# A change to a kernel

A Trainium2 kernel in raw Bass. Each change is traced through the code before it is run; then its result is given, and at the end why.

## The inputs

From the reference program:

~~~python
D_MODEL = 2048
BATCH = 1
SEQ = 1024
DEPTH = 1
DEC_BATCH = 1
DEC_SEQ = 32
PAST_LEN = 512
CHUNK = 64
HEAD_DIM = 64
MIX_WIDTH = D_MODEL
N_HEADS_TOTAL = MIX_WIDTH // HEAD_DIM
H_A = 3 * N_HEADS_TOTAL // 8
H_B = 3 * N_HEADS_TOTAL // 8
H_B_KV = H_B // 3
H_C = N_HEADS_TOTAL - H_A - H_B
W_A = H_A * HEAD_DIM
W_B = H_B * HEAD_DIM
KV_B = H_B_KV * HEAD_DIM
W_C = H_C * HEAD_DIM
SB_BLOCK = 128
WINDOW = 128
B_PREV_CHUNKS = WINDOW // CHUNK
C_PREV_CHUNKS = 8
C_REACH = C_PREV_CHUNKS * CHUNK
REL_CLIP = 128
NORM_EPS = 1e-6
MASK_VALUE = -1e30
SPLIT_SIZES = (W_A, W_A, W_A, W_A, W_B, KV_B, KV_B, W_B, W_C, W_C, W_C, W_C)
D_IN = sum(SPLIT_SIZES)
kernel_name = 'hybrid_streaming_sb_swa_chunkband_step'
_drawn_inputs = setup_inputs
def setup_inputs(seed: int = 0) -> dict:
    key = jax.random.key(seed)
    ks = jax.random.split(key, 14)
    lb, lc = min(WINDOW, PAST_LEN), min(C_REACH, PAST_LEN)
    f32 = jnp.float32
    return {
        'x_prompt': jax.random.normal(ks[0], (BATCH, SEQ, D_MODEL), f32),
        'x_sample': jax.random.normal(ks[1], (DEC_BATCH, DEC_SEQ, D_MODEL), f32),
        'cache_a_k': jax.random.normal(ks[2], (DEPTH, DEC_BATCH, PAST_LEN, H_A, HEAD_DIM), f32),
        'cache_a_v': jax.random.normal(ks[3], (DEPTH, DEC_BATCH, PAST_LEN, H_A, HEAD_DIM), f32),
        'cache_b_k': jax.random.normal(ks[4], (DEPTH, DEC_BATCH, lb, H_B_KV, HEAD_DIM), f32),
        'cache_b_v': jax.random.normal(ks[5], (DEPTH, DEC_BATCH, lb, H_B_KV, HEAD_DIM), f32),
        'cache_c_k': jax.random.normal(ks[6], (DEPTH, DEC_BATCH, lc, H_C, HEAD_DIM), f32),
        'cache_c_v': jax.random.normal(ks[7], (DEPTH, DEC_BATCH, lc, H_C, HEAD_DIM), f32),
        'norm_pre': 1.0 + 0.1 * jax.random.normal(ks[8], (DEPTH, D_MODEL), f32),
        'norm_post': 1.0 + 0.1 * jax.random.normal(ks[9], (DEPTH, D_MODEL), f32),
        'w_in': jax.random.normal(ks[10], (DEPTH, D_MODEL, D_IN), f32) * D_MODEL ** -0.5,
        'w_out': jax.random.normal(ks[11], (DEPTH, MIX_WIDTH, D_MODEL), f32) * MIX_WIDTH ** -0.5,
        'attn_sinks': 0.5 * jax.random.normal(ks[12], (DEPTH, H_B), f32),
        'rel_bias': 0.1 * jax.random.normal(ks[13], (DEPTH, H_C, 2 * REL_CLIP + 1), f32),
    }
def setup_inputs(seed=0):
    import zlib
    import numpy as np
    out = dict(_drawn_inputs(seed))
    spreads = {}
    factors = {'attn_sinks': 6.947, 'rel_bias': 7.318}
    for name, (base, spread) in spreads.items():
        noise = np.random.default_rng([zlib.crc32(name.encode()), seed]).standard_normal(out[name].shape)
        drawn = base * np.exp(spread * noise) if base else spread * noise
        out[name] = jnp.asarray(drawn.astype(out[name].dtype))
    for name, factor in factors.items():
        out[name] = (out[name] * factor).astype(out[name].dtype)
    return out
~~~

## The kernel

This version passes the check below. Parts that the changes do not touch are left out, as marked.

~~~python
from contextlib import ExitStack
import concourse.bass as bass
import numpy as np
from concourse import mybir
F32, F32R, BF16 = mybir.dt.float32, mybir.dt.float32r, mybir.dt.bfloat16
ALU, ACT, AX = mybir.AluOpType, mybir.ActivationFunctionType, mybir.AxisListType
P = 128
D = 2048
KT = D // P
SEQ, DEC, PAST = 1024, 32, 512
TOK = SEQ + DEC
GROUPS = 3
# ... lines 13 to 29 left out
PIECE = 512
RING = 4
# ... lines 32 to 143 left out
def act_plan():
# ... lines 145 to 158 left out
    for pos in range(4):
        plan += [(out_piece_at(pos) + 3.4, "out_hi", 0, pos), (mixed_at(LOAD_OF[KORD[pos]]) + 2.6 + 0.6 * pos, "mixed_hi", 0, pos)]
# ... lines 161 to 170 left out
def dve_plan():
# ... lines 172 to 177 left out
            if kind == "a":
                plan += [(s + 1.2, "cap", u, i), (s + 2.3, "stick", u, i)]
            else:
                plan += [(s + 0.35 * pace(u, i), "biased", u, i), (s + pace(u, i), "normed", u, i)]
        if kind != "a":
            plan.append((START[u][0] + 0.1, "bias", u, 0))
        plan += [(gate_at(u) - 0.1 + 1.2 * n, "gate", u, n) for n in range(3)]
        if kind != "b":
            plan += [(group_end_at(u, k) + 0.6, "mix", u, k) for k in range(3)]
        else:
            plan.append((max(unit_end_at(u), gate_at(u) + 2.3) + 0.9, "mix", u, 0))
    for pos in range(4):
        plan += [(out_piece_at(pos) + 4.2, "out_lo", 0, pos), (mixed_at(LOAD_OF[KORD[pos]]) + 3.4 + 0.6 * pos, "mixed_lo", 0, pos)]
    return sorted(plan, key=lambda e: e[0])
def sp_plan():
    plan = [(piece_at(T, q), "piece", T, q) for T in range(1, TILES) for q in range(4)]
    for u in range(NU):
        if NEW_KV[u]:
            plan += [(TURNS["keys", u] + 1.6, "store_keys", u, 0), (TURNS["values", u] + 1.6, "store_values", u, 0),
                     (TURNS["rows", u] + 1.4, "store_rows", u, 0),
                     (SLOT[u] + 3.0, "cache_keys", u, 0), (SLOT[u] + 4.0, "cache_values", u, 0)]
        if UNITS[u][0] != "a":
            plan.append((bias_at(u), "bias", u, 0))
        plan.append((max(unit_end_at(u), gate_at(u) + 2.3) + 1.6, "store_mixed", u, 0))
    plan += [(out_piece_at(pos), "out_piece", 0, pos) for pos in range(4)]
    plan += [(mixed_at(n), "load_mixed", 0, n) for n in range(len(MIXED_LOADS))]
    return sorted(plan, key=lambda e: e[0])
KORD = [0, 1, 2, 3, 4, 5, 6, 7, 8, 12, 13, 14, 15, 9, 10, 11]
MIXED_LOADS = ((0, 1), (1, 4), (4, 8), (8, 9), (12, 16), (9, 10), (10, 12))
# ... lines 207 to 213 stand in the diff
TILES_BEFORE = [sum(len(TOKSETS[g]) for g, _ in CHUNKS[:c]) for c in range(len(CHUNKS) + 1)]
def build(nc, x_prompt, x_sample, cache_a_k, cache_a_v, cache_b_k, cache_b_v, cache_c_k, cache_c_v,
          norm_pre, norm_post, w_in, w_out, attn_sinks, rel_bias, alibi,
          y_prompt, y_sample, ak_p, av_p, ak_s, av_s, bk_p, bv_p, bk_s, bv_s, ck_p, cv_p, ck_s, cv_s):
    ctx = ExitStack()
    with ctx:
        ORIGIN, FLOATS = 16512, 53060
        ctx.enter_context(nc.sbuf_tensor("whole", [P, FLOATS], F32))
        at = [0]
        def place(name, shape, dt, floats, offset=None):
            if offset is None:
                offset = at[0]
                at[0] += floats
                assert at[0] <= FLOATS, at[0]
            return nc.alloc_sbuf_tensor_at(name, shape, dt, offset=ORIGIN + 4 * offset)
        def sem(name):
            return ctx.enter_context(nc.semaphore(name))
        ACT_N = KT * TOK
        act_hi_t = place("act_hi", [P, ACT_N + P - DEC], F32R, ACT_N + P - DEC)
        act_lo_t = place("act_lo", [P, ACT_N + P - DEC], F32R, ACT_N + P - DEC)
        act_hi = act_hi_t[:, 0:ACT_N].rearrange("p (k t) -> p k t", k=KT)
        act_lo = act_lo_t[:, 0:ACT_N].rearrange("p (k t) -> p k t", k=KT)
        res_hi = place("res_hi", [P, KT, TOK], F32, 0, 0)
        res_lo = place("res_lo", [P, KT, TOK], F32, 0, ACT_N + P - DEC)
        ring0 = at[0]
        w_raw = place("w_raw", [P, RING, PIECE], F32, RING * PIECE)
        w_lo = place("w_lo", [P, RING, PIECE], F32R, 0, ring0)
        w_hi = place("w_hi", [P, RING, PIECE], F32R, RING * PIECE)
        mask_c = place("mask_c", [P, 512], F32, 512)
# ... lines 243 to 283 left out
        def bank(b, n=512, r=P, c=0):
            return ps[0:r, 512 * b + c:512 * b + c + n]
        def z_bank(key):
            return 3 + 2 * SETS[key][0]
        def head_bank(u, i, h):
            return 3 + 2 * h if UNITS[u][0] == "c" else z_bank((u, i)) + h
        def wait_turned(eng, key):
            for side in SETS[key]:
                eng.wait_ge(set_free[side], SET_USE[key, side])
        X = 3
        O_BANK = 7
        mixed_d = nc.dram_tensor("mixed_scratch", (D, TOK), F32, kind="Internal").ap()
        ext_d = nc.dram_tensor("rel_ext", (H_C, 384), F32, kind="Internal")
        toep_d = nc.dram_tensor("rel_toeplitz", (H_C, P, 2 * P), F32, kind="Internal").ap()
        x_in = [sem(f"x_in{i}") for i in range(3)]
        gain_in = sem("gain_in")
        x_sq, x_var, x_std, x_rstd, x_norm = (sem(n) for n in ("x_sq", "x_var", "x_std", "x_rstd", "x_norm"))
        xt_done, x_hi, x_lo = sem("xt_done"), sem("x_hi"), sem("x_lo")
        consts, zeroed = sem("consts"), sem("zeroed")
        rel_in, ext_made, ext_out, toep_out = sem("rel_in"), sem("ext_made"), sem("ext_out"), sem("toep_out")
        raw_in = [sem(f"raw_in{i}") for i in range(RING)]
        hi_made, lo_made, piece_used = sem("hi_made"), sem("lo_made"), sem("piece_used")
        proj_done, proj_out = sem("proj_done"), sem("proj_out")
        kc_in, vc_in = sem("kc_in"), sem("vc_in")
        k_stored, v_stored, cache_moved = sem("k_stored"), sem("v_stored"), sem("cache_moved")
        z_ready = sem("z_ready")
        set_free = [sem("set_free0"), sem("set_free1")]
        e_ready, e_capped, l_ready, sp_ready, sum_ready, t_ready, w_ready, carry_ready = (
            sem(n) for n in ("e_ready", "e_capped", "l_ready", "sp_ready", "sum_ready", "t_ready", "w_ready", "carry_ready"))
        s_biased, p_exp, den_made, p_normed = (sem(n) for n in ("s_biased", "p_exp", "den_made", "p_normed"))
        wt_done, pv_done = sem("wt_done"), sem("pv_done")
        gate_exp, gate_capped, gate_ln, gate_sum, gate_sig, gate_made, mix_made, mix_stored = sem("gate_exp"), sem("gate_capped"), sem("gate_ln"), sem("gate_sum"), sem("gate_sig"), sem("gate_made"), sem("mix_made"), sem("mix_stored")
        o_kept = sem("o_kept")
# ... lines 317 to 322 stand in the diff
        yv_sum, yv_var, yv_std, yv_rstd = (sem(n) for n in ("yv_sum", "yv_var", "yv_std", "yv_rstd"))
        res_in = [sem("res_in0"), sem("res_in1")]
        late_res_in = [sem(f"late_res_in{i}") for i in range(5)]
        fin_made, y_stored, late_stored = sem("fin_made"), sem("y_stored"), sem("late_stored")
        w_in_v = w_in[0].rearrange("(k p) c -> p k c", p=P)
        w_out_v = w_out[0].rearrange("(k p) c -> p k c", p=P)
        CONSTS = 9
        PARTS_OUT = {"a": ((PAST, SEQ), (0, PAST), (SEQ, TOK)), "c": ((0, PAST), (PAST, SEQ), (SEQ, TOK))}
        PARTS_OUT["b"] = PARTS_OUT["c"]
        def step_no(u, i):
            return STEP0[u] + i + 1
        def band_no(u, i):
            return BAND0[u] + i + 1
        def head_no(u, t):
            return HEAD0[u] + t + 1
        def pv_no(u, n):
            return PV0[u] + n + 1
        def late_res(j):
            return (res_hi, res_lo)[j // 2][:, 8 * (j % 2):8 * (j % 2) + 8, P:3 * P]
        def mix_no(u, k):
# ... lines 343 to 348 stand in the diff
            kind = UNITS[u][0]
            if m < TT:
                n = m + 1 if kind == "a" else min(m + 1, 2 if kind == "b" else 5)
                return [(None, m + 1 - n + c, P) for c in range(n)]
            return [(c, None, P) for c in range(1 if kind == "b" else 4)] + [(None, TT, DEC)]
        def unit_cols(what, u):
            kind, i, r = UNITS[u]
            base = {"a": dict(q=A_Q, k=A_K, v=A_V, g=A_G), "b": dict(q=B_Q, k=B_K, v=B_V, g=B_G),
                    "c": dict(q=C_Q, k=C_K, v=C_V, g=C_G)}[kind][what]
            if kind == "b" and what in "qg":
                h0 = 2 * REP * i + r
                return [base + DH * h0, base + DH * (h0 + REP)]
            return [base + P * i]
        def caches_of(u):
            kind, i, r = UNITS[u]
            return {"a": (cache_a_k, cache_a_v), "b": (cache_b_k, cache_b_v), "c": (cache_c_k, cache_c_v)}[kind]
        def cache_blocks(u):
            return 1 if UNITS[u][0] == "b" else 4
        def units_of(kv):
            return [u for u in range(NU) if KV[u] == kv]
        def half_of(j, half):
            tt = TOKSETS[1][j]
            rows = rows_of(tt)
            o = y[0:rows, j, 1024 * half:1024 * half + 1024]
            if tt < TT:
                return o.rearrange("p (k c) -> p k c", c=256), late_res(j)[:, 4 * half:4 * half + 4, :]
            return o, x_res[half][0:rows, :]
        block = ctx.enter_context(nc.Block())
        @block.sync
        def _(sp):
# ... lines 379 to 456 left out
            def out_piece(c, pos):
                g, n = CHUNKS[c]
                pc = P3 + KT * c + pos
                if pos >= RING:
                    sp.wait_ge(piece_used, 3 * TILES + (KT - 1) * c + pos - 3)
# ... lines 462 to 465 left out
                elif pos < 3:
                    sp.wait_ge(piece_used, 3 * TILES + (KT - 1) * c - 2 + pos)
                else:
                    sp.wait_ge(y_done, TILES_BEFORE[c])
                sp.dma_start(w_raw[:, pc % RING, :], w_out_v[:, KORD[pos], PIECE * n:PIECE * n + PIECE]).then_inc(raw_in[pc % RING], 16)
            def mixed_load(n):
# ... lines 472 to 483 left out
                sp.dma_start(act_lo[:, k0:k1, :].bitcast(F32),
# ... lines 485 to 494 left out
                elif what == "store_rows":
                    wait_turned(sp, ("rows", u))
                    store_sample(u, 0)
                    store_sample(u, 1)
                elif what == "cache_keys":
                    sp.wait_ge(k_stored, 32 * (KV[u] + 1))
                    cache_in(u, 0)
                elif what == "cache_values":
                    if u:
                        sp.wait_ge(pv_done, PV0[u])
                    cache_in(u, 1)
                elif what == "bias":
                    bias_load(u)
                elif what == "store_mixed":
                    store_mixed(u)
                elif what == "out_piece":
                    out_piece(0, n)
                elif what == "load_mixed":
                    mixed_load(n)
            def gain_chunk(c):
                n = CHUNKS[c][1]
                if c >= 2:
                    sp.wait_ge(y_out, TILES_BEFORE[c - 1])
                sp.dma_start(post_gain[c % 2], norm_post[0, PIECE * n:PIECE * n + PIECE].partition_broadcast(P)).then_inc(post_in[c % 2], 16)
            def late_residual(j):
                tt = TOKSETS[1][j]
                if tt < TT:
                    sp.wait_ge(y_done, TILES_BEFORE[NCH])
                    sp.dma_start(late_res(j), x_prompt[0, P * tt:P * tt + P, :].rearrange("p (k c) -> p k c", c=256)).then_inc(late_res_in[j], 16)
# ... lines 524 to 529 stand in the diff
                tt, half = divmod(e, 2)
                c = slice(1024 * half, 1024 * half + 1024)
                if tt < TT:
                    sp.dma_start(x_res[half], x_prompt[0, P * tt:P * tt + P, c]).then_inc(res_in[half], 16)
                else:
# ... lines 535 to 546 stand in the diff
            late_residual(4)
            for j, tt in enumerate(TOKSETS[1]):
                for half in (0, 1):
                    c = slice(1024 * half, 1024 * half + 1024)
                    sp.wait_ge(fin_made, 2 * tt + half + 1)
                    if tt < TT:
                        sp.dma_start(y_prompt[0, P * tt:P * tt + P, c], y[:, j, c]).then_inc(late_stored, 16)
                    else:
                        sp.dma_start(y_sample[0, :, c], y[0:DEC, j, c]).then_inc(late_stored, 16)
        @block.tensor
        def _(pe):
            mm = nc.tensor.matmul
            def x_tile(t):
                rows = rows_of(t)
                for g in range(4):
                    pe.wait_ge(x_norm, t + 1)
                    if t:
                        pe.wait_ge(x_lo, 4 * t + g - 3)
                    for c in range(4):
                        last = nc.tensor.transpose(bank(X + g, rows, P, rows * c),
                                                   x_t[t % 3][0:rows, P * (4 * g + c):P * (4 * g + c) + P],
                                                   ident[0:rows, 0:rows])
                    last.then_inc(xt_done, 1)
            def product(g, q):
                for kk in range(4):
                    k = 4 * q + kk
                    wh, wl = w_hi[:, q, P * kk:P * kk + P], w_lo[:, q, P * kk:P * kk + P]
                    ah, al = act_hi[:, k, GN * g:GN * g + GN], act_lo[:, k, GN * g:GN * g + GN]
                    mm(bank(g, GN), wh, ah, start=(k == 0), stop=False)
                    mm(bank(g, GN), wh, al, start=False, stop=False)
                    last = mm(bank(g, GN), wl, ah, start=False, stop=(k == KT - 1))
# ... lines 578 to 614 left out
            def stick_scores(u, i):
                m, k0, w = A_STEPS[i]
                zb, keys = z_bank((u, i)), kT[KV[u] % 2]
                if m < TT:
                    diagonal = k0 + w == P * (m + 1)
                    if diagonal:
                        for h in range(2):
                            mm(bank(zb + h, P, P, w - P), ident_b[:, :], mask_b[:, :], start=True, stop=False, skip_group_check=True)
                    for h in range(2):
                        hp = slice(DH * h, DH * h + DH)
                        last = mm(bank(zb + h, w), qT[hp, P * m:P * m + P], keys[hp, k0:k0 + w],
                                  start=not diagonal, stop=True, skip_group_check=True)
                else:
                    cached_keys_in(u)
                    mm(bank(zb + 1, DEC, 2 * DEC), ident_b[:, 0:2 * DEC], mask_s[:, :], start=True, stop=False, skip_group_check=True)
                    mm(bank(zb, PAST, 2 * DEC), qbd[:, :], kcT, start=True, stop=True, skip_group_check=True)
                    last = mm(bank(zb + 1, DEC, 2 * DEC), qbd[:, :], keys[:, SEQ:TOK], start=False, stop=True, skip_group_check=True)
                last.then_inc(z_ready, 1)
            def band_scores(u, m):
# ... lines 634 to 643 left out
                for src, k0, w, c in parts:
                    for h in range(2):
                        hp = slice(DH * h, DH * h + DH)
                        last = mm(bank(head_bank(u, m, h), w, rows, c), qT[hp, P * m:P * m + rows], src[hp, k0:k0 + w],
# ... lines 648 to 650 left out
            def stick_turn(u, i):
                m, k0, w = A_STEPS[i]
                zb, s = z_bank((u, i)), stick[(STEP0[u] + i) % 2]
                if m < TT:
                    for h in range(2):
                        for c in range(w // P):
                            last = nc.tensor.transpose(bank(zb + h, P, P, P * c), s[:, w * h + P * c:w * h + P * c + P], ident[:, :])
                else:
                    r = 2 * DEC
                    for c in range(4):
                        nc.tensor.transpose(bank(zb, r, P, r * c), s[0:r, P * c:P * c + P], ident[0:r, 0:r])
                    last = nc.tensor.transpose(bank(zb, r, DEC, r * 4), s[0:r, PAST:PAST + DEC], ident[0:r, 0:r])
                last.then_inc(wt_done, 1)
            def band_turn(u, m):
                rows = rows_of(m)
                for h in range(2):
                    pe.wait_ge(p_normed, head_no(u, 2 * m + h))
                    p = b_s[(STEP0[u] + m) % 2][:, h, :] if UNITS[u][0] == "b" else c_s[h]
                    for n, (_, _, keys) in enumerate(blocks_of(u, m)):
                        last = nc.tensor.transpose(bank(head_bank(u, m, h), rows, keys, rows * n), p[0:rows, P * n:P * n + keys],
# ... lines 671 to 685 left out
            def stick_values(u, i):
# ... lines 687 to 691 left out
                if m < TT:
                    c = P * (m % 4)
                    n = w // P
                    for b in range(n):
                        for h in range(2):
                            hp = slice(DH * h, DH * h + DH)
                            last = mm(ps[hp, 512 * O_BANK + c:512 * O_BANK + c + P], v_nat[KV[u] % 2][:, k0 // P + b, hp],
# ... lines 699 to 701 left out
                else:
                    cached_values_in(u)
                    blks = blocks_of(u, m)
                    for b, blk in enumerate(blks):
                        for h in range(2):
                            hp = slice(DH * h, DH * h + DH)
                            c = 2 * DEC * b + DEC * h
                            last = mm(ps[hp, 512 * O_BANK:512 * O_BANK + DEC], value_rows(u, blk, h), wt[:, c:c + DEC],
                                      start=(b == 0), stop=(b == len(blks) - 1), skip_group_check=True)
                last.then_inc(pv_done, 1)
            def band_values(u, m):
                kind = UNITS[u][0]
                o_free(u, m)
                if m == 0:
                    values_in(u)
                if m == TT:
                    cached_values_in(u)
                rows, blks = rows_of(m), blocks_of(u, m)
                c = P * (m % 4)
                for b, blk in enumerate(blks):
                    for h in range(2):
                        hp = slice(DH * h, DH * h + DH)
                        pt = b_pt[(PV0[u] + m) % 2][:, 256 * h:256 * h + 256] if kind == "b" else c_pt[h]
                        last = mm(ps[hp, 512 * O_BANK + c:512 * O_BANK + c + rows], value_rows(u, blk, h),
                                  pt[:, rows * b:rows * b + rows],
                                  start=(b == 0), stop=(b == len(blks) - 1), skip_group_check=True)
                last.then_inc(pv_done, 1)
            def turn_blocks(zb, src):
                for n in range(8):
                    last = nc.tensor.transpose(bank(zb + n // 4, P, P, P * (n % 4)), src[:, P * n:P * n + P], ident[:, :])
                last.then_inc(z_ready, 1)
            def out_mm(c, pos, j):
                g, n = CHUNKS[c]
                k, s = KORD[pos], TILES_BEFORE[c] + j
                slot = (P3 + KT * c + pos) % RING
                if pos == 0 and s >= 8:
                    pe.wait_ge(y_out, s - 7)
                elif pos == 0 and s < 3:
# ... lines 740 to 748 stand in the diff
                    last.then_inc(piece_used, 1)
            pe.wait_ge(consts, CONSTS)
            for t in range(TT + 1):
                x_tile(t)
                if t in (3, 6):
                    first_project(t // 3 - 1)
            first_project(GROUPS - 1)
            for _, what, u, n in pe_plan():
                if what == "product":
                    project(u, n)
                elif what == "scores":
                    set_ready((u, n))
                    if n == 0:
                        operands_in(u)
                    if UNITS[u][0] == "a":
                        stick_scores(u, n)
                    else:
                        band_scores(u, n)
                elif what == "turn" and UNITS[u][0] == "a":
                    pe.wait_ge(w_ready, step_no(u, n))
                    stick_turn(u, n)
                elif what == "turn":
                    band_turn(u, n)
                elif what == "values":
                    wait_turned(pe, (u, n))
                    if UNITS[u][0] == "a":
                        stick_values(u, n)
                    else:
                        band_values(u, n)
# ... lines 778 to 785 left out
                elif what == "turn_rows":
                    set_ready(("rows", u))
                    pe.wait_ge(proj_out, 3 * TILE_OF["v", u] + 3)
                    zb = z_bank(("rows", u))
                    nc.tensor.transpose(bank(zb, P, DEC), kT[KV[u] % 2][:, SEQ:TOK], ident[:, :])
                    nc.tensor.transpose(bank(zb, P, DEC, P), tmp[:, SEQ:TOK], ident[:, :]).then_inc(z_ready, 1)
                elif what == "turn_cache":
                    set_ready(("cache", u))
                    pe.wait_ge(kc_in, 16 * (KV[u] + 1))
                    zb = z_bank(("cache", u))
                    for b in range(cache_blocks(u)):
                        last = nc.tensor.transpose(bank(zb, P, P, P * b), kc[:, b, :], ident[:, :])
                    last.then_inc(z_ready, 1)
                elif what == "output":
                    pe.wait_ge(mx_lo, n + 1)
                    pe.wait_ge(lo_made, P3 + n + 1)
                    for j in range(3):
                        out_mm(0, n, j)
            pe.wait_ge(o_kept, kept_no(NU - 1, 2))
            wait_turned(pe, (NU - 1, STEPS["b"] - 2))
            wait_turned(pe, (NU - 1, STEPS["b"] - 1))
            for pos in range(LEAD):
                out_mm(0, pos, 3)
            for c, (g, n) in enumerate(CHUNKS):
                tiles = len(TOKSETS[g])
                by_tile = LAST_PIECES if c + 1 == len(CHUNKS) else 0
                for pos in range(0 if c else LEAD, KT - by_tile):
                    if c == 0:
                        pe.wait_ge(mx_lo, pos + 1)
                    pe.wait_ge(lo_made, P3 + KT * c + pos + 1)
                    for j in range(tiles):
# ... lines 817 to 824 stand in the diff
            fn = nc.scalar.activation
            def x_std_of(t):
                rows = rows_of(t)
                act.wait_ge(x_in[t % 3], 16 * (t // 3 + 1))
                fn(squares_x[0:rows, :], x_t[t % 3][0:rows, :], ACT.Square, accum_out=ssq[0:rows, t:t + 1]).then_inc(x_sq, 1)
                act.wait_ge(x_var, t + 1)
                fn(std_x[0:rows, t % 3:t % 3 + 1], var[0:rows, t:t + 1], ACT.Sqrt).then_inc(x_std, 1)
            def x_high(t):
                rows = rows_of(t)
                for g in range(4):
                    act.wait_ge(xt_done, 4 * t + g + 1)
                    fn(act_hi[:, 4 * g:4 * g + 4, P * t:P * t + rows],
                       bank(X + g, 4 * rows).rearrange("p (k t) -> p k t", k=4), ACT.Copy).then_inc(x_hi, 1)
            def high(T, q):
                act.wait_ge(raw_in[q], RAW[T])
                fn(w_hi[:, q, :], w_raw[:, q, :], ACT.Copy).then_inc(hi_made, 1)
            x_std_of(0)
            for t in range(TT + 1):
                if t < TT:
                    x_std_of(t + 1)
                x_high(t)
                if t == 1:
                    for q in range(4):
                        high(0, q)
            act.preload_act_table_set("natural_log_exp_and_others")
            def stick_view(ap, u, i):
                m, k0, w = A_STEPS[i]
                if m < TT:
                    return ap[:, 0:2 * w].rearrange("p (h k) -> p h k", h=2)
# ... lines 854 to 860 left out
            def turned_out(u, i):
# ... lines 862 to 865 left out
                if kind == "a":
# ... lines 867 to 870 left out
                    if m < TT:
                        last = fn(stick_view(wt, u, i), z_view(u, i), ACT.Copy)
                    else:
                        r = 2 * DEC
                        fn(wt[:, 0:4 * r], bank(zb, 4 * r), ACT.Copy)
                        last = fn(wt[0:DEC, 4 * r:5 * r], bank(zb, r, DEC, 4 * r), ACT.Copy)
                elif kind == "c":
                    if PV0[u] + i:
                        act.wait_ge(pv_done, PV0[u] + i)
                    for h in range(2):
                        zh = head_bank(u, i, h)
                        if i < TT:
                            nk = P * len(blocks_of(u, i))
                            last = fn(c_pt[h][:, 0:nk], bank(zh, nk), ACT.Copy)
                        else:
                            fn(c_pt[h][:, 0:4 * DEC], bank(zh, 4 * DEC), ACT.Copy)
                            last = fn(c_pt[h][0:DEC, 4 * DEC:5 * DEC], bank(zh, DEC, DEC, 4 * DEC), ACT.Copy)
                        if h == 0:
                            last.then_inc(set_free[0], 1)
                else:
# ... lines 891 to 894 left out
                    if m < TT:
                        nk = P * len(blocks_of(u, m))
                        last = fn(pt[:, :, 0:nk], z[:, :, 0:nk], ACT.Copy)
                    else:
                        fn(pt[:, :, 0:DEC], z[:, :, 0:DEC], ACT.Copy)
                        last = fn(pt[0:DEC, :, DEC:2 * DEC], z[0:DEC, :, DEC:2 * DEC], ACT.Copy)
                last.then_inc(set_free[SETS[key][-1]], 1)
            def softmax(u, i):
# ... lines 903 to 906 left out
                for h in range(2):
# ... lines 908 to 910 left out
                    fn(s, s, ACT.Exp, bias=neg_max[0:rows, t:t + 1], scale=-1.0,
                       accum_out=row_sum[0:rows, t:t + 1]).then_inc(p_exp, 1)
            def out_high(c, pos):
                pc = P3 + KT * c + pos
                act.wait_ge(raw_in[pc % RING], RAW[TILES - 1] + 16 * (pc // 4 - TILES + 1))
                fn(w_hi[:, pc % RING, :], w_raw[:, pc % RING, :], ACT.Copy).then_inc(hi_made, 1)
            def mixed_hi(pos):
                k = KORD[pos]
                act.wait_ge(mixed_in[LOAD_OF[k]], 16)
                fn(act_hi[:, k, :], act_lo[:, k, :].bitcast(F32), ACT.Copy).then_inc(mx_hi, 1)
            for _, what, u, n in act_plan():
# ... lines 922 to 928 left out
                elif what == "exp":
# ... lines 930 to 932 left out
                    fn(stick_view(stick[(STEP0[u] + n) % 2], u, n), z_view(u, n), ACT.Exp).then_inc(e_ready, 1)
                elif what == "ln":
                    act.wait_ge(e_capped, step_no(u, n))
                    e = stick_view(stick[(STEP0[u] + n) % 2], u, n)
                    fn(e, e, ACT.Ln, bias=1.0).then_inc(l_ready, 1)
                elif what == "weights":
                    act.wait_ge(t_ready, step_no(u, n))
                    e = stick_view(stick[(STEP0[u] + n) % 2], u, n)
                    fn(e, e, ACT.Exp).then_inc(w_ready, 1)
# ... lines 942 to 945 left out
                elif what == "gate":
                    if n == 0:
                        act.wait_ge(proj_out, 3 * TILE_OF["g", u] + 3)
                        fn(tmp, gT, ACT.Exp, scale=-1.0).then_inc(gate_exp, 1)
                    elif n == 1:
                        act.wait_ge(gate_capped, u + 1)
                        fn(tmp, tmp, ACT.Ln, bias=1.0).then_inc(gate_ln, 1)
                    else:
                        act.wait_ge(gate_sum, u + 1)
                        fn(tmp, tmp, ACT.Exp, scale=-1.0).then_inc(gate_sig, 1)
                elif what == "keep":
# ... lines 957 to 960 left out
                    fn(oT[:, a:b], bank(O_BANK, b - a), ACT.Copy).then_inc(o_kept, 1)
                elif what == "keys":
# ... lines 963 to 965 left out
                    fn(k_nat[:, 0:8, :], ps[:, 512 * z_bank(key):512 * z_bank(key) + 1024].rearrange("p (b c) -> p b c", b=8),
                       ACT.Copy).then_inc(set_free[SETS[key][0]], 1)
                elif what == "values":
                    act.wait_ge(z_ready, Z_COUNT[key])
                    if KV[u] >= 2:
                        act.wait_ge(v_stored, 32 * (KV[u] - 1))
                        act.wait_ge(pv_done, PV0[units_of(KV[u] - 2)[-1] + 1])
                    fn(v_nat[KV[u] % 2][:, 0:8, :], ps[:, 512 * z_bank(key):512 * z_bank(key) + 1024].rearrange("p (b c) -> p b c", b=8),
                       ACT.Copy).then_inc(set_free[SETS[key][0]], 1)
                elif what == "rows":
                    act.wait_ge(z_ready, Z_COUNT[key])
                    if KV[u]:
                        act.wait_ge(k_stored, 32 * KV[u])
                    if KV[u] >= 2:
                        act.wait_ge(v_stored, 32 * (KV[u] - 1))
                    fn(k_nat[0:DEC, 8, :], bank(z_bank(key), P, DEC), ACT.Copy)
                    fn(v_nat[KV[u] % 2][0:DEC, 8, :], bank(z_bank(key), P, DEC, P), ACT.Copy).then_inc(set_free[SETS[key][0]], 1)
                elif what == "cache":
                    act.wait_ge(z_ready, Z_COUNT[key])
                    n_keys = P * cache_blocks(u)
                    fn(kcT[:, 0:n_keys], bank(z_bank(key), n_keys), ACT.Copy).then_inc(set_free[SETS[key][0]], 1)
            def std_of(tt):
                rows = rows_of(tt)
                act.wait_ge(yv_var, tt + 1)
                fn(std_y[0:rows, tt:tt + 1], var_y[0:rows, tt:tt + 1], ACT.Sqrt).then_inc(yv_std, 1)
            def squares(c, j):
                g, n = CHUNKS[c]
                s, tt = TILES_BEFORE[c] + j, TOKSETS[g][j]
                rows = rows_of(tt)
# ... lines 995 to 1002 stand in the diff
            act.wait_ge(k_stored, 32 * (NA + NB + NC))
            act.wait_ge(v_stored, 32 * (NA + NB + NC))
            for c, (g, n) in enumerate(CHUNKS):
                tiles = len(TOKSETS[g])
                last_chunk = c + 1 == len(CHUNKS)
                for pos in range(KT - 1):
                    if pos == KT - 2 and not last_chunk:
                        if c == NCH:
                            act.wait_ge(y_stored, 16 * len(TOKSETS[0]))
                        squares(c, 0)
                    following_high(c, pos)
                    if c == 0 and pos + 4 < KT:
                        mixed_hi(pos + 4)
# ... lines 1016 to 1021 stand in the diff
                        std_of(TOKSETS[1][j - 1])
                if last_chunk:
                    std_of(TOKSETS[1][-1])
                following_high(c, KT - 1)
        @block.vector
        def _(dve):
            v = nc.vector
            v.memset(act_hi_t[:, ACT_N:].bitcast(F32), 0.0)
            v.memset(act_lo_t[:, ACT_N:].bitcast(F32), 0.0).then_inc(zeroed, 1)
            v.memset(qbd[:, :], 0.0).then_inc(zeroed, 1)
            dve.wait_ge(rel_in, 16)
            v.tensor_copy(ext[:, 0:P], tab[:, 2 * CLIP:2 * CLIP + 1].broadcast_to([H_C, P])).then_inc(ext_made, 1)
            v.tensor_copy(ext[:, P:P + 2 * CLIP], tab[:, 2 * CLIP - 1::-1]).then_inc(ext_made, 1)
            dve.wait_ge(gain_in, 16)
            def refined_rstd(r, var_, s, n):
                t = newton[0:r.shape[0], :]
                v.reciprocal(r, r).then_inc(s, 1)
                dve.wait_ge(s, 4 * n + 1)
                v.scalar_tensor_tensor(t, r, var_, r, ALU.mult, ALU.mult).then_inc(s, 1)
                dve.wait_ge(s, 4 * n + 2)
                v.tensor_scalar(t, t, -0.5, 1.5, ALU.mult, ALU.add).then_inc(s, 1)
                dve.wait_ge(s, 4 * n + 3)
                v.tensor_tensor(r, r, t, ALU.mult).then_inc(s, 1)
                dve.wait_ge(s, 4 * n + 4)
            def x_scale(t):
                rows = rows_of(t)
                r, var_ = std_x[0:rows, t % 3:t % 3 + 1], var[0:rows, t:t + 1]
                dve.wait_ge(x_sq, t + 1)
# ... lines 1050 to 1054 left out
            def x_low(t):
                rows = rows_of(t)
                for g in range(4):
                    dve.wait_ge(x_hi, 4 * t + g + 1)
                    v.tensor_tensor(act_lo[:, 4 * g:4 * g + 4, P * t:P * t + rows],
                                    bank(X + g, 4 * rows).rearrange("p (k t) -> p k t", k=4),
                                    act_hi[:, 4 * g:4 * g + 4, P * t:P * t + rows].bitcast(F32),
                                    ALU.subtract).then_inc(x_lo, 1)
            def low(pc):
                slot = pc % RING
                dve.wait_ge(hi_made, pc + 1)
                v.tensor_tensor(w_lo[:, slot, :], w_raw[:, slot, :], w_hi[:, slot, :].bitcast(F32), ALU.subtract).then_inc(lo_made, 1)
# ... lines 1067 to 1074 left out
            def tile_out(T, g):
# ... lines 1076 to 1082 left out
                if what != "q":
                    v.tensor_copy(d, bank(g, GN)).then_inc(proj_out, 1)
# ... lines 1085 to 1092 left out
                v.tensor_scalar(d, bank(g, GN), SCALE, None, ALU.mult).then_inc(proj_out, 1)
# ... lines 1094 to 1103 left out
            def mix(u, k):
# ... lines 1105 to 1112 left out
                v.tensor_tensor(gT[:, a:b], bank(O_BANK, b - a), gT[:, a:b], ALU.mult).then_inc(mix_made, 1)
            def stick_chain(u, i):
# ... lines 1115 to 1136 left out
                v.tensor_tensor(both, z, both, ALU.subtract).then_inc(t_ready, 1)
            def biased(u, i):
# ... lines 1139 to 1148 left out
                for h in range(2):
                    t = 2 * m + h
                    z = bank(head_bank(u, i, h), nk, rows)
# ... lines 1152 to 1188 left out
            def mixed_lo(pos):
                k = KORD[pos]
                dve.wait_ge(mx_hi, pos + 1)
                v.tensor_tensor(act_lo[:, k, :], act_lo[:, k, :].bitcast(F32), act_hi[:, k, :].bitcast(F32),
                                ALU.subtract).then_inc(mx_lo, 1)
# ... lines 1194 to 1220 left out
            def with_gain(c, j):
                g, n = CHUNKS[c]
                s = TILES_BEFORE[c] + j
                rows = rows_of(TOKSETS[g][j])
                dve.wait_ge(post_in[c % 2], 16 * (c // 2 + 1))
                dve.wait_ge(y_sq, s + 1)
                v.tensor_tensor(y[0:rows, j, PIECE * n:PIECE * n + PIECE], bank(s % 8, 512, rows),
                                post_gain[c % 2][0:rows, :], ALU.mult).then_inc(y_out, 1)
            def variance(tt):
                vy = var_y[0:rows_of(tt), tt:tt + 1]
                v.tensor_reduce(vy, ssq_y[0:rows_of(tt), 4 * tt:4 * tt + 4], AX.X, ALU.add).then_inc(yv_sum, 1)
                dve.wait_ge(yv_sum, tt + 1)
                v.tensor_scalar(vy, vy, 1.0 / D, EPS, ALU.mult, ALU.add).then_inc(yv_var, 1)
            def scale_of(tt):
                dve.wait_ge(yv_std, tt + 1)
                refined_rstd(std_y[0:rows_of(tt), tt:tt + 1], var_y[0:rows_of(tt), tt:tt + 1], yv_rstd, tt)
            def finish(j, half):
                tt = TOKSETS[0][j]
                if half == 0:
                    scale_of(tt)
                cols = slice(1024 * half, 1024 * half + 1024)
                dve.wait_ge(y_out, TILES_BEFORE[NCH - 1] + j + 1)
                dve.wait_ge(res_in[half], 16 * (j + 1))
                v.scalar_tensor_tensor(y[:, j, cols], y[:, j, cols], std_y[:, tt:tt + 1], x_res[half], ALU.mult, ALU.add).then_inc(fin_made, 1)
            def finish_late(j):
                tt = TOKSETS[1][j]
                scale_of(tt)
                dve.wait_ge(y_out, TILES_BEFORE[2 * NCH - 1] + j + 1)
                dve.wait_ge(late_res_in[j], 16)
# ... lines 1250 to 1257 stand in the diff
                last_chunk = c + 1 == len(CHUNKS)
                for pos in range(KT - 1):
                    if pos == KT - 2 and not last_chunk:
                        with_gain(c, 0)
# ... lines 1262 to 1267 stand in the diff
                    with_gain(c, j)
                    if last_chunk:
                        variance(TOKSETS[1][j])
                        if j:
                            finish_late(j - 1)
                if last_chunk:
                    finish_late(tiles - 1)
                following_low(c, KT - 1)
                if c == NCH - 1:
                    for tt in TOKSETS[0]:
                        variance(tt)
        @block.gpsimd
        def _(pool):
            gp = nc.gpsimd
            gp.dma_start(tab, rel_bias[0]).then_inc(rel_in, 16)
            gp.memset(ident[:, :], 0.0).then_inc(consts, 1)
            gp.memset(ident_b[:, :], 0.0).then_inc(consts, 1)
            gp.memset(mask_b[:, :], NEG).then_inc(consts, 1)
            gp.memset(mask_s[:, :], NEG).then_inc(consts, 1)
            pool.wait_ge(consts, 4)
            for m in (ident, ident_b):
                gp.affine_select(out=m[:, :], in_=m[:, :], compare_op=ALU.not_equal, fill=1.0, base=0,
                                 pattern=[[-1, P]], channel_multiplier=1).then_inc(consts, 1)
            gp.affine_select(out=mask_b[:, :], in_=mask_b[:, :], compare_op=ALU.is_ge, fill=0.0, base=0,
                             pattern=[[1, P]], channel_multiplier=-1).then_inc(consts, 1)
            gp.affine_select(out=mask_s[:, :], in_=mask_s[:, :], compare_op=ALU.is_ge, fill=0.0, base=DEC,
                             pattern=[[1, DEC]], channel_multiplier=-1).then_inc(consts, 1)
            pool.wait_ge(consts, 8)
            gp.affine_select(out=mask_s[0:DEC, :], in_=mask_s[0:DEC, :], compare_op=ALU.is_ge, fill=0.0, base=0,
# ... lines 1297 to 1344 left out
~~~

## The check

Each version is built for the chip and then run in the instruction-level simulator with its race detector on. The run must end, and the outputs must be finite and agree with the reference within bounds. A version can fail by a data race, a semaphore race, a deadlock, NaN or inf, wrong values, a read of memory that it has not written, or a refusal by the build. The simulator fills memory that was never written with NaN and refuses most reads of bytes that still belong to an earlier tile.

## Change 1, to the kernel above

~~~diff
--- before.py
+++ after.py
@@ -207,7 +207,8 @@
 LOAD_OF = {k: n for n, (a, b) in enumerate(MIXED_LOADS) for k in range(a, b)}
 TOKSETS = ((0, 1, 2, 3), (4, 5, 6, 7, 8))
 NCH = D // PIECE
-LAST_PIECES = 4
+LATE = 4
+LAST_PIECES = LATE + RING
 LEAD = 3
 P3 = 4 * TILES
 CHUNKS = [(g, n) for g in range(2) for n in range(NCH)]
@@ -317,6 +318,8 @@
         c_bias_in, b_bias_in = sem("c_bias_in"), [sem("b_bias_in0"), sem("b_bias_in1")]
         bias_made = sem("bias_made")
         mixed_in = [sem(f"mixed_in{i}") for i in range(len(MIXED_LOADS))]
+        late_in = [sem(f"late_in{i}") for i in range(LATE)]
+        late_hi, late_lo = sem("late_hi"), sem("late_lo")
         mx_hi, mx_lo = sem("mx_hi"), sem("mx_lo")
         post_in = [sem("post_in0"), sem("post_in1")]
         y_done, y_sq, y_out = sem("y_done"), sem("y_sq"), sem("y_out")
@@ -343,6 +346,10 @@
             return 3 * u + k + 1 if u < B0 else 3 * B0 + u - B0 + 1
         def kept_no(u, k):
             return 3 * (u - B0) + k + 1
+        def late_part(t, i):
+            return t[:, 4 * i:4 * i + 4, 3 * P:4 * P]
+        def piece_view(ap):
+            return ap.rearrange("p (k c) -> p k c", c=P)
         def rows_of(t):
             return P if t < TT else DEC
         def blocks_of(u, m):
@@ -524,6 +531,11 @@
                 else:
                     sp.wait_ge(fin_made, 2 * len(TOKSETS[0]))
                     sp.dma_start(x_res_all[0:DEC, :], x_sample[0]).then_inc(late_res_in[j], 16)
+            def late_piece(i):
+                sp.wait_ge(y_done, TILES_BEFORE[NCH])
+                g, n = CHUNKS[-1]
+                sp.dma_start(late_part(res_lo, i),
+                             piece_view(w_out_v[:, KORD[KT - LATE + i], PIECE * n:PIECE * n + PIECE])).then_inc(late_in[i], 16)
             def residual(e):
                 if e >= 2:
                     sp.wait_ge(fin_made, e - 1)
@@ -535,12 +547,14 @@
                     sp.dma_start(x_res[half][0:DEC, :], x_sample[0, :, c]).then_inc(res_in[half], 16)
             for c, (g, n) in enumerate(CHUNKS):
                 gain_chunk(c)
-                for pos in range(RING, KT):
+                for pos in range(RING, KT if c + 1 < len(CHUNKS) else KT - LATE):
                     out_piece(c, pos)
                     if c == NCH and pos >= 8:
                         residual(pos - 8)
                     if c == NCH + 1 and pos in (7, 9, 11, 13):
                         late_residual(pos // 2 - 3)
+                    if c == NCH + 2 and pos < RING + LATE:
+                        late_piece(pos - RING)
                 if c + 1 < len(CHUNKS):
                     for pos in range(RING):
                         out_piece(c + 1, pos)
@@ -740,9 +754,13 @@
                     pe.wait_ge(proj_out, 3 * (TILES - 1) + s + 1)
                 t0 = TOK * k + P * TOKSETS[g][j]
                 th, tl = act_hi_t[:, t0:t0 + P], act_lo_t[:, t0:t0 + P]
-                mm(bank(s % 8), th, w_hi[:, slot, :], start=(pos == 0), stop=False)
-                mm(bank(s % 8), th, w_lo[:, slot, :], start=False, stop=False)
-                last = mm(bank(s % 8), tl, w_hi[:, slot, :], start=False, stop=(pos == KT - 1))
+                out, wh, wl = bank(s % 8), w_hi[:, slot, :], w_lo[:, slot, :]
+                if c + 1 == len(CHUNKS) and pos >= KT - LATE:
+                    i = pos - KT + LATE
+                    out, wh, wl = piece_view(out), late_part(act_hi, i), late_part(act_lo, i)
+                mm(out, th, wh, start=(pos == 0), stop=False)
+                mm(out, th, wl, start=False, stop=False)
+                last = mm(out, tl, wh, start=False, stop=(pos == KT - 1))
                 if pos == KT - 1:
                     last.then_inc(y_done, 1)
                 elif j == len(TOKSETS[g]) - 1:
@@ -817,8 +835,10 @@
                         out_mm(c, pos, j)
                 for j in range(tiles):
                     for pos in range(KT - by_tile, KT):
-                        if j == 0:
+                        if j == 0 and pos < KT - LATE:
                             pe.wait_ge(lo_made, P3 + KT * c + pos + 1)
+                        elif j == 0:
+                            pe.wait_ge(late_lo, pos - KT + LATE + 1)
                         out_mm(c, pos, j)
         @block.scalar
         def _(act):
@@ -995,8 +1015,11 @@
                 act.wait_ge(y_done, s + 1)
                 fn(y[0:rows, j, PIECE * n:PIECE * n + PIECE], bank(s % 8, 512, rows), ACT.Square,
                    accum_out=ssq_y[0:rows, 4 * tt + n:4 * tt + n + 1]).then_inc(y_sq, 1)
+            def late_high(i):
+                act.wait_ge(late_in[i], 16)
+                fn(late_part(act_hi, i), late_part(res_lo, i), ACT.Copy).then_inc(late_hi, 1)
             def following_high(c, pos):
-                if pos + RING < KT:
+                if pos + RING < (KT if c + 1 < len(CHUNKS) else KT - LATE):
                     out_high(c, pos + RING)
                 elif c + 1 < len(CHUNKS):
                     out_high(c + 1, pos + RING - KT)
@@ -1016,6 +1039,8 @@
                     if c == NCH and pos == 0:
                         for tt in TOKSETS[0]:
                             std_of(tt)
+                    if c == NCH + 2 and KT - LATE - 2 <= pos < KT - 2:
+                        late_high(pos - KT + LATE + 2)
                 for j in range(0 if last_chunk else 1, tiles):
                     squares(c, j)
                     if last_chunk and j:
@@ -1250,8 +1275,12 @@
                 for half in (0, 1):
                     o, r = half_of(j, half)
                     v.scalar_tensor_tensor(o, o, std_y[0:rows_of(tt), tt:tt + 1], r, ALU.mult, ALU.add).then_inc(fin_made, 1)
+            def late_low(i):
+                dve.wait_ge(late_hi, i + 1)
+                v.tensor_tensor(late_part(act_lo, i), late_part(res_lo, i), late_part(act_hi, i).bitcast(F32),
+                                ALU.subtract).then_inc(late_lo, 1)
             def following_low(c, pos):
-                if KT * c + pos + RING < KT * len(CHUNKS):
+                if KT * c + pos + RING < KT * len(CHUNKS) - LATE:
                     low(P3 + KT * c + pos + RING)
             for c, (g, n) in enumerate(CHUNKS):
                 tiles = len(TOKSETS[g])
@@ -1262,6 +1291,8 @@
                     following_low(c, pos)
                     if c == 0 and pos + 4 < KT:
                         mixed_lo(pos + 4)
+                    if c == NCH + 2 and KT - LATE - 2 <= pos < KT - 2:
+                        late_low(pos - KT + LATE + 2)
                     if c == NCH and 4 <= pos < 4 + 2 * len(TOKSETS[0]):
                         finish((pos - 4) // 2, pos % 2)
                 for j in range(0 if last_chunk else 1, tiles):
~~~

### Trace

1. The hunks, in order.
 - Constants: `LATE = 4`, `LAST_PIECES` goes from 4 to 8.
 - Semaphores: `late_in[0..3]`, `late_hi`, `late_lo`.
 - Helpers: `late_part(t, i)` is k rows 4i..4i+3, columns 384..511 of a [P,16,1056] view; `piece_view` splits 512 into 4 x 128.
 - SP: `late_piece(i)` loads into `res_lo`; the last chunk's ring loads stop at pos 11; `late_piece` is issued in chunk 6 at pos 4..7.
 - PE: `out_mm` takes late operands for pos 12..15 of chunk 7; the by-tile loop waits on `late_lo`.
 - ACT: `late_high`, fewer `out_high` calls, `late_high` issued in chunk 6 at pos 10..13.
 - DVE: `late_low`, fewer `low` calls, `late_low` at the same positions.

2. Numbers. `TOKSETS` has 4 and 5 tiles and `NCH` is 4, so there are 8 chunks. `TILES_BEFORE[4]` = 16, `TILES_BEFORE[7]` = 31. TT = 8 and TOK = 1056. The last chunk is c = 7, with (g, n) = (1, 3).

3. Are the bytes free when the DMA lands? `res_lo` is placed at offset ACT_N + P - DEC, exactly where `act_lo_t` starts, so `late_part(res_lo, i)` is columns 384..511 of `act_lo`, which held token tile 3. Group 0 is the only reader of tile 3. `late_piece` has `sp.wait_ge(y_done, TILES_BEFORE[NCH])`, 16, which is raised by the final matmul of the 16th group-0 tile. The Trainium skill's TensorE page says matmuls complete in program order, so all earlier group-0 reads are over. The ACT and DVE accesses made while splitting the mixed data precede those matmuls through `mx_lo`.

4. Does any group-1 matmul read those columns as activations? `t0 = TOK * k + P * tile` for tiles 4..8. Tile 4 reads 512..639. Tile 7 ends at 1023. Tile 8 starts at 1024 and takes 128 elements: 32 real ones, then columns 0..95 of the next k row (zeroed padding after k = 15). Columns 384..511 are touched by none.

5. Do the late residuals collide? `late_res(j)` uses `P:3 * P`, columns 128..383, in `res_hi` and `res_lo`. The new region begins at 384, so they abut without sharing a byte. Placements of `y`, `x_res` and `post_gain` are in left-out lines; the printed overlays into the activation area are only these strided ones.

6. The raw-to-split chain. The `late_piece(i)` DMA raises `late_in[i]` by 16, one semaphore per piece and used once, so `act.wait_ge(late_in[i], 16)` means that the whole piece landed. ACT writes `late_part(act_hi, i)` and raises `late_hi`. DVE waits for `i + 1`, reads `res_lo` and `act_hi`, and overwrites the same bytes as `act_lo`. ACT's read of the raw data finished before `late_hi` rose. The DVE output lies exactly over its input, element for element; fp32 `tensor_tensor` has no two-port split, so no displaced overlap arises. `late_lo` then reaches PE, carrying ACT's write with it. All four counts on `late_hi` and `late_lo` have one incrementer each.

7. Indices. In chunk 6 SP issues pos 4, 5, 6, 7 as i = 0, 1, 2, 3. ACT and DVE use pos 10..13, with i = pos - 12 + 2: 10 gives 0, 13 gives 3. The loop `range(KT - 1)` reaches 14, so all four run. PE at pos 12 has i = 0 and waits for `late_lo` 1; pos 15 has i = 3 and waits for 4. The load takes `KORD[KT - LATE + i]`, KORD[12..15], matching `k = KORD[pos]`. Its columns are 1536..2047, those of chunk 7.

8. Does the ring still balance? For c = 7, SP loads pos 4..11. `out_high` needs `pos + RING < 12`, so pos 0..7 give 4..11. In DVE, 112 + pos + 4 < 124 also gives pos 0..7. In chunk 6, ACT pos 12..15 still prepare pieces 0..3 of chunk 7, and DVE's indices 112..115 are below 124. Every `lo_made` count that PE waits for exists: its highest wait is for pos 11.

9. Eight pieces by tile with a four-slot ring: could a slot be overwritten while tiles still need it? PE runs pos 0..7 over all five tiles, then each tile over pos 8..15. Pieces 8..11 fill slots 0..3 and nothing is loaded after them. Piece 11's load waits for piece 7's `piece_used`, raised in the first loop. Pieces 12..15 lie outside the ring. The extra `piece_used` increments at pos 8..14 on the last tile meet no later wait.

10. Cycle of waits? ACT at chunk 6 pos 10 needs `late_in[0]`. SP issues that after `out_piece(6, 4)`, which needs PE to have used piece (6, 0), whose split was issued at chunk 5. `late_in[3]` follows `out_piece(6, 7)`, likewise behind PE using (6, 3). ACT has already passed `out_high(6, 14)` by pos 10, whose own load is later on SP. DVE's `late_low` waits only on ACT. The chain runs backwards to completed work and closes on nothing ahead.

11. The matmul operands. The moving operand is [128, 4, 128] with row step 1056, F32R; the output is `piece_view(bank)`, contiguous, 512 fp32 in one bank. The weights were split the same way, so column 128k + c meets output k, c. Partitions come from dim 0 and later dims stay in the row. Banks for s = 31..35 are 7, 0, 1, 2, 3, distinct, so no group shares a bank while open. `start` is still only at pos 0 and `stop` at pos 15.

12. Types and space. ACT writes F32R from F32, and DVE writes F32R with `act_hi` bitcast to F32, like the ordinary pieces. No SBUF is added. Six semaphores are added against the 256 on the core, of which some are reserved; the printed declarations are short of that.

13. Weighing. The riskiest access is the DMA into live `act_lo` storage, closed by `sp.wait_ge(y_done, TILES_BEFORE[NCH])` together with tile 8's over-read ending at column 95. The in-place subtraction is closed by `dve.wait_ge(late_hi, i + 1)`. No fault stands on the printed lines; the remaining doubt is the hidden placement of buffers. The forecast is that the version will pass.

Verdict before the run: it passes the check (chance of passing: 90 in 100).

### Result

The version passed the check. It also gave the right result on a Trainium2 chip.

## Why change 1 passed

A near version failed with a data race:

~~~text
RaceCondition: Single-core race (core 0)
WRITE(res_lo_52) without proper synchronization with prior op READ(act_lo_50) which is PE instruction #12156, but this WRITE is only synchronized with PE instructions through #12141. The current op is SDMA packets on HWDGE queue of SP (qSPDynamicHW) engines 0,1,2,3,4,5,6,7,8,9,10,11,12,13,14,15 (#537 on engine 0).
Prior Instruction I-14784 :  PE Matmult out=[dt.float32@ps_set+3072:[[4096, 128], [1, 512]]] in=[dt.float32r@w_hi_55_set+512:[[2048, 128], [1, 512]], dt.float32r@act_lo_50_set+2080:[[16992, 128], [1, 128]]] start_tensor_calc=False stop_tensor_calc=False tile_size=(128, 128) tile_position=(0, 0)  update:S[piece_used]++1
[cut]
~~~

From that version to this one:

~~~diff
--- before.py
+++ after.py
@@ -208,5 +208,5 @@
 TOKSETS = ((0, 1, 2, 3), (4, 5, 6, 7, 8))
 NCH = D // PIECE
-LATE = 8
+LATE = 4
 LAST_PIECES = LATE + RING
 LEAD = 3
@@ -348,5 +348,5 @@
             return 3 * (u - B0) + k + 1
         def late_part(t, i):
-            return t[:, 4 * (i % 4):4 * (i % 4) + 4, 3 * P * (i // 4):3 * P * (i // 4) + P]
+            return t[:, 4 * i:4 * i + 4, 3 * P:4 * P]
         def piece_view(ap):
             return ap.rearrange("p (k c) -> p k c", c=P)
~~~

The easiest break is tile 8. `th, tl` take 128 columns from `t0 = TOK * k + P * 8`, but only 32 belong to that row, so the other 96 are columns 0..95 of the next k row, in every group-1 chunk. The late DMA's own wait is `y_done` 16, which covers group 0; the `out_piece` issued before it on SP covers group-1 reads only up to an early piece of chunk 6. It is therefore safe only if its columns have no group-1 reader after that. `t[:, 4 * i:4 * i + 4, 3 * P:4 * P]` gives columns 384..511, old tile 3: above the over-read and `late_res` (128..383), below tile 4 at 512.

The near version's `3 * P * (i // 4)` put pieces 0..3 at columns 0..127. Its message blames a read at `act_lo_50_set+2080`, which is 1056 + 1024: k = 1, tile 8, reaching columns 0..95 of row 2. Offset 3072 is bank 6, and `w_hi` +512 is slot 1, so this is likely chunk 6, s = 30, pos 1. The write is likely `late_piece(0)`, rows 0..3, issued behind `out_piece(6, 4)`, which waits only for piece (6, 0). That fits synchronization through #12141, 15 instructions (5 tiles x 3 matmuls) before #12156. The message states the rule: a write needs an order after a prior read of its bytes.

The trace in hindsight. The forecast was right. Step 4 decided it: it found the over-read of "columns 0..95 of the next k row" and set it against 384..511; step 13 named the same access as the riskiest. Step 5 left open the placement of `y`, `x_res` and `post_gain`, which stands in left-out lines; the run reports no conflict there, and the correct chip result fits this without proving an order. Step 12 counted only the printed semaphores, and the build accepted the total. The near version was not run on a chip in what is shown; its raced columns feed output rows 32..127 of tile 8, which `rows_of` discards.

To carry over. When a DMA reuses parts of a live operand buffer, compare its columns with the full width each matmul reads, including a short last tile's run into the next row, and check which reads the DMA's wait covers.
